# A change to a kernel

A Trainium2 kernel in Tile for eight cores. Each change is traced through the code before it is run; then its result is given, and at the end why.

## The inputs

From the reference program:

~~~python
D_MODEL = 1024
BATCH = 1
SEQ = 512
DEPTH = 1
D_MIX = D_MODEL
C_CONV = D_MIX // 4
C_POOL = D_MIX // 4
C_ATTN = D_MIX - C_CONV - C_POOL
DIFF_HEADS = 4
DIFF_HEAD_DIM = C_ATTN // (2 * DIFF_HEADS)
CONV_WIDTH = 31
POOL_WINDOWS = (2, 4, 8, 16)
POOL_GROUP = C_POOL // len(POOL_WINDOWS)
N_IN = 2 * C_CONV + C_POOL + 3 * C_ATTN
N_EXPERT_GROUPS = 4
EXPERTS_PER_GROUP = 4
N_EXPERTS = N_EXPERT_GROUPS * EXPERTS_PER_GROUP
D_EXPERT = D_MODEL // 4
MOE_TOP_K = 2
ATTN_BLOCK = 128
NORM_EPS = 1e-6
kernel_name = "hymba_conv_pool_diffattn_hmoe"
_drawn_inputs = setup_float32
def setup_float32(seed: int = 0) -> dict:
    key = jax.random.key(0)
    ks = iter(jax.random.split(key, 40))
    L = DEPTH
    def nrm(shape, scale):
        return jax.random.normal(next(ks), shape, jnp.float32) * scale
    def gain(shape):
        return 1.0 + nrm(shape, 0.02)
    return {
        "x": nrm((BATCH, SEQ, D_MODEL), 1.0),
        "attn_norm_g": gain((L, D_MODEL)),
        "w_in": nrm((L, D_MODEL, N_IN), D_MODEL ** -0.5),
        "conv_w": nrm((L, CONV_WIDTH, C_CONV), CONV_WIDTH ** -0.5),
        "conv_b": nrm((L, C_CONV), 0.02),
        "conv_ln_g": gain((L, C_CONV)),
        "conv_ln_b": nrm((L, C_CONV), 0.02),
        "conv_pw_w": nrm((L, C_CONV, C_CONV), C_CONV ** -0.5),
        "conv_pw_b": nrm((L, C_CONV), 0.02),
        "pool_w": nrm((L, len(POOL_WINDOWS), POOL_GROUP, POOL_GROUP), POOL_GROUP ** -0.5),
        "pool_scale": gain((L, C_POOL)),
        "q_norm_g": gain((L, DIFF_HEAD_DIM)),
        "k_norm_g": gain((L, DIFF_HEAD_DIM)),
        "lambda_q1": nrm((L, DIFF_HEAD_DIM), 0.1),
        "lambda_k1": nrm((L, DIFF_HEAD_DIM), 0.1),
        "lambda_q2": nrm((L, DIFF_HEAD_DIM), 0.1),
        "lambda_k2": nrm((L, DIFF_HEAD_DIM), 0.1),
        "attn_sub_norm_g": gain((L, 2 * DIFF_HEAD_DIM)),
        "w_out": nrm((L, D_MIX, D_MODEL), D_MIX ** -0.5),
        "ffn_norm_g": gain((L, D_MODEL)),
        "router_g_w": nrm((L, D_MODEL, N_EXPERT_GROUPS), D_MODEL ** -0.5),
        "router_g_b": nrm((L, N_EXPERT_GROUPS), 0.01),
        "router_e_w": nrm((L, D_MODEL, N_EXPERTS), D_MODEL ** -0.5),
        "router_e_b": nrm((L, N_EXPERTS), 0.01),
        "w_gate": nrm((L, N_EXPERTS, D_MODEL, D_EXPERT), D_MODEL ** -0.5),
        "w_up": nrm((L, N_EXPERTS, D_MODEL, D_EXPERT), D_MODEL ** -0.5),
        "w_down": nrm((L, N_EXPERTS, D_EXPERT, D_MODEL), D_EXPERT ** -0.5),
    }
def setup_float32(seed=0):
    import zlib
    import numpy as np
    out = dict(_drawn_inputs(seed))
    spreads = {}
    factors = {'conv_b': 4.198,
     'conv_ln_g': 26.146,
     'conv_ln_b': 25.375,
     'conv_pw_b': 18.929,
     'pool_scale': 21.121,
     'q_norm_g': 5.093,
     'k_norm_g': 4.612,
     'lambda_k1': 2.715,
     'attn_sub_norm_g': 17.171,
     'router_g_b': 64.0,
     'router_e_b': 54.403,
     'ffn_norm_g': 7.729}
    for name, (base, spread) in spreads.items():
        noise = np.random.default_rng([zlib.crc32(name.encode()), seed]).standard_normal(out[name].shape)
        drawn = base * np.exp(spread * noise) if base else spread * noise
        out[name] = __import__('jax').numpy.asarray(drawn.astype(out[name].dtype))
    for name, factor in factors.items():
        out[name] = (out[name] * factor).astype(out[name].dtype)
    return out
def setup_inputs():
    return {k: jnp.asarray(v).astype(jnp.bfloat16) for k, v in setup_float32(0).items()}
~~~

## The kernel

This version passes the check below. Parts that the changes do not touch are left out, as marked.

~~~python
import numpy as np
import ml_dtypes
import concourse.bass as bass
from concourse import mybir
BF = mybir.dt.bfloat16
F32 = mybir.dt.float32
FR = mybir.dt.float32r
AF = mybir.ActivationFunctionType
ALU = mybir.AluOpType
AX = mybir.AxisListType
ET = mybir.EngineType
EPS = 1e-6
NEG = -1.0e30
MESH = ("core_a", "core_b", "hbm")
def input_shard_spec():
    return {
        "w_gate": (None, MESH, None, None),
        "w_up": (None, MESH, None, None),
        "w_down": (None, MESH, None, None),
    }
def _core_constants():
    c = np.zeros((8, 128, 132), np.float32)
# ... lines 23 to 41 left out
def _sum_selectors():
    s = np.zeros((128, 4, 64), np.float32)
    for R in range(8):
        for i in range(16):
            for j in range(4):
                s[R * 16 + i, j, 16 * j + i] = 1.0
    return s.astype(ml_dtypes.bfloat16)
CHUNKS = ((0, 256), (256, 256), (512, 256), (768, 128), (896, 128))
def kernel(tc, ins, outs):
# ... lines 51 to 56 left out
    GROUPS = [list(range(8))]
# ... lines 58 to 61 left out
    ):
        def psum(tag, bufs, dtype=F32, shape=None):
            return pp.tile(shape or [128, 512], dtype, name=tag, tag=tag, bufs=bufs)
        def split(name, shape, src, eng=None):
            hi = sb.tile(shape, BF, name=name + "_h")
            lo = sb.tile(shape, BF, name=name + "_l")
            nc.scalar.copy(hi[:], src)
            (eng or nc.vector).tensor_tensor(lo[:], src, hi[:], ALU.subtract)
            return hi, lo
        early = tc.sbuf_pool(name="ea", bufs=1)
        ea = early.__enter__()
        x_sb = [ea.tile([128, 1024], BF, name=f"x{i}") for i in range(4)]
        wqkv = ea.tile([128, 8, 256], BF, name="wqkv")
        wcp = sb.tile([128, 8, 768], BF, name="wcp")
        x_own = sb.tile([128, 1024], BF, name="x_own")
        ident = sb.tile([128, 128], BF, name="ident")
        identf = sb.tile([128, 128], F32, name="identf")
        cst = sb.tile([128, 132], F32, name="cst")
        va = sb.tile([128, 128], BF, name="va")
        vb = sb.tile([128, 128], BF, name="vb")
        vec = sb.tile([128, 128], BF, name="vec")
        sgate = sb.tile([16, 256], BF, name="sgate")
        sel = sb.tile([128, 4, 64], BF, name="sel")
        w_out = sb.tile([128, 8, 1024], BF, name="w_out")
        w_pw = sb.tile([128, 2, 256], BF, name="w_pw")
        w_pool = sb.tile([128, 2, 128], BF, name="w_pool")
        wr = sb.tile([128, 8, 20], BF, name="wr")
        wrf = ea.tile([128, 8, 20], F32, name="wrf")
        wrh = sb.tile([128, 8, 20], BF, name="wrh")
        wrl = sb.tile([128, 8, 20], BF, name="wrl")
        rb = sb.tile([64, 20], BF, name="rb")
        wg = [sb.tile([128, 8, 256], BF, name=f"wg{e}") for e in range(2)]
        wu = [sb.tile([128, 8, 256], BF, name=f"wu{e}") for e in range(2)]
        e1_out = sb.tile([128, 8, 64], F32, name="e1_out")
        hfa = [sb.tile([128, 8, 4, 64], BF, name=f"hfa{i}") for i in range(2)]
        nla = sb.tile([128, 8, 64], F32, name="nla")
        gat = sb.tile([16, 8, 64], BF, name="gat")
        rs = [sb.tile([128, 4, w], BF, name=f"rs{c}") for c, (_, w) in enumerate(CHUNKS)]
        fin = [sb.tile([64, 8, 256], BF, name=f"fin{c}") for c in range(4)]
# ... lines 101 to 103 left out
        warm = sb.tile([128, 512], BF, name="warm")
# ... lines 105 to 109 left out
        nc.vector.memset(w_pool[:], 0.0)
        nc.gpsimd.memset(ident[:], 0.0)
        nc.gpsimd.affine_select(out=ident[:], in_=ident[:], pattern=[[-1, 128]], compare_op=ALU.not_equal, fill=1.0, base=0, channel_multiplier=1)
        nc.sync.dma_start(out=va[0:8, :], in_=ins["attn_norm_g"][0].rearrange("(k p) -> k p", p=128))
        nc.sync.dma_start(out=x_sb[0][:], in_=x[0, 0:128, :])
        apid = nc.scalar.partition_id()
        nc.scalar.dma_start(out=wqkv[:, :, 0:64], in_=wv[:, :, bass.ds(apid * 64 + 768, 64)])
        nc.scalar.dma_start(out=wqkv[:, :, 64:128], in_=wv[:, :, bass.ds(apid * 64 + 1280, 64)])
        nc.scalar.preload_act_table_set("natural_log_exp_and_others")
        for i in range(1, 4):
            nc.sync.dma_start(out=x_sb[i][:], in_=x[0, 128 * i:128 * i + 128, :])
        pid = nc.sync.partition_id()
        nc.sync.dma_start(out=wqkv[:, :, 128:256], in_=wv[:, :, bass.ds((pid // 2) * 128 + 1792, 128)])
        nc.sync.dma_start(out=vb[8:9, 0:64], in_=ins["q_norm_g"][0:1, :])
        nc.sync.dma_start(out=vb[8:9, 64:128], in_=ins["k_norm_g"][0:1, :])
        for n, nm in enumerate(("lambda_q1", "lambda_k1", "lambda_q2", "lambda_k2")):
            nc.sync.dma_start(out=vb[9 + n:10 + n, 0:64], in_=ins[nm][0:1, :])
        nc.sync.dma_start(out=cst[:], in_=cst_d[bass.ds(pid, 1), :, :].rearrange("o p k -> (o p) k"))
        nc.sync.dma_start(out=vec[16:78, :], in_=ins["conv_w"][0].rearrange("j (h p) -> (j h) p", p=128))
        def vec2(at, nm):
            nc.sync.dma_start(out=vec[at:at + 2, :], in_=ins[nm][0].rearrange("(k p) -> k p", p=128))
        def out_half(half):
            nc.sync.dma_start(out=w_out[:, 4 * half:4 * half + 4, :], in_=ins["w_out"][0, 512 * half:512 * half + 512, :].rearrange("(k p) n -> p k n", p=128))
        def pool_group(g):
            o = (g % 2) * 64
            nc.sync.dma_start(out=w_pool[o:o + 64, g // 2, o:o + 64], in_=ins["pool_w"][0, g, :, :])
        vec2(86, "pool_scale")
        nc.sync.dma_start(out=vec[88:89, :], in_=ins["attn_sub_norm_g"][0:1, :])
        nc.sync.dma_start(out=wcp[:], in_=wv[:, :, 0:768])
        nc.sync.dma_start(out=vec[8:16, :], in_=ins["ffn_norm_g"][0].rearrange("(k p) -> k p", p=128))
        vec2(78, "conv_b")
        vec2(80, "conv_ln_g")
        vec2(82, "conv_ln_b")
        vec2(84, "conv_pw_b")
        out_half(1)
        nc.sync.dma_start(out=x_own[0:64, :], in_=x[0, bass.ds(pid * 64, 64), :])
        pool_group(0)
        pool_group(1)
        out_half(0)
        pool_group(2)
        pool_group(3)
        nc.sync.dma_start(out=w_pw[:], in_=ins["conv_pw_w"][0].rearrange("(k p) n -> p k n", p=128))
        nc.sync.dma_start(out=wr[:, :, 0:4], in_=ins["router_g_w"][0].rearrange("(k p) n -> p k n", p=128))
        nc.sync.dma_start(out=wr[:, :, 4:20], in_=ins["router_e_w"][0].rearrange("(k p) n -> p k n", p=128))
        nc.sync.dma_start(out=rb[:, 0:4], in_=ins["router_g_b"][0, :].partition_broadcast(64))
        nc.sync.dma_start(out=rb[:, 4:20], in_=ins["router_e_b"][0, :].partition_broadcast(64))
        nc.sync.dma_start(out=sgate[:], in_=sg_d[bass.ds(pid, 1), :, :].rearrange("o p k -> (o p) k"))
        nc.sync.dma_start(out=sel[:], in_=sel_d[:, :, :])
        def late_loads():
            for t in wg + wu:
                nc.vector.memset(t[:, 0, 0:1], 0.0)
            for e in range(2):
                nc.sync.dma_start(out=wg[e][:], in_=ins["w_gate"][0, e].rearrange("(k p) n -> p k n", p=128))
                nc.sync.dma_start(out=wu[e][:], in_=ins["w_up"][0, e].rearrange("(k p) n -> p k n", p=128))
        tabs = ea.tile([128, 512], F32, name="tabs")
        epst = sb.tile([128, 1], F32, name="epst")
        ones_bf = sb.tile([128, 128], BF, name="ones_bf")
        ones_f = sb.tile([128, 128], F32, name="ones_f")
        eps64 = sb.tile([128, 2, 128], BF, name="eps64")
        epsf = sb.tile([128, 128], F32, name="epsf")
        blkr = sb.tile([128, 128], FR, name="blkr")
        ones_r = sb.tile([128, 128], FR, name="ones_r")
        identc = sb.tile([128, 128], F32, name="identc")
        blk = sb.tile([128, 128], F32, name="blk")
        shift = sb.tile([128, 128], BF, name="shift")
        xT = sb.tile([128, 8, 544], BF, name="xT")
        gA = sb.tile([128, 8], F32, name="gA")
        gB = sb.tile([128, 16], F32, name="gB")
        vecT = sb.tile([128, 128], F32, name="vecT")
        wh = ea.tile([128, 8, 256], BF, name="wh")
        wl = ea.tile([128, 8, 256], BF, name="wl")
        wf = ea.tile([128, 8, 128], F32, name="wf")
        st = sb.tile([128, 5, 4], F32, name="st")
        d1 = ea.tile([128, 544], FR, name="d1")
        dg = ea.tile([128, 512], BF, name="dg")
        eps2 = sb.tile([128, 1], F32, name="eps2")
        v_sb = ea.tile([128, 4, 128], FR, name="v_sb")
        qh = ea.tile([128, 512], BF, name="qh")
        ql = ea.tile([128, 512], BF, name="ql")
        kh = ea.tile([128, 2, 2, 256], BF, name="kh")
        o_sb = sb.tile([128, 512], F32, name="o_sb")
        hw = ea.tile([128, 8, 96], F32, name="hw")
        rown = sb.tile([128, 96], F32, name="rown")
        cw = sb.tile([128, 62], BF, name="cw")
        diag = [sb.tile([128, 31, 128], BF, name=f"diag{h}") for h in range(2)]
        p0 = ea.tile([128, 2, 96], F32, name="p0")
        sA = ea.tile([128, 2, 96], F32, name="sA")
        sB = ea.tile([128, 2, 96], F32, name="sB")
        sC = ea.tile([128, 2, 96], F32, name="sC")
        sD = ea.tile([128, 2, 96], F32, name="sD")
        dsum = sb.tile([128, 2, 64], F32, name="dsum")
        hTo = [sb.tile([128, 8, 96], BF, name=f"hTo{q}") for q in range(2)]
        cen = sb.tile([128, 256], FR, name="cen")
        cenf = sb.tile([128, 256], F32, name="cenf")
        yb = sb.tile([128, 2, 64], FR, name="yb")
        xc, ec, mixP = (sb.tile([128, 2, 64], F32, name=n) for n in ("xc", "ec", "mixP"))
        xq = sb.tile([128, 2, 64], BF, name="xq")
        rl = sb.tile([128, 64], F32, name="rl")
        oa = sb.tile([128, 4, 64], F32, name="oa")
        oq = sb.tile([128, 4, 64], BF, name="oq")
        ol = sb.tile([128, 256], F32, name="ol")
        mixA = sb.tile([128, 4, 64], F32, name="mixA")
        mixA2 = [sb.tile([128, 4, 64], BF, name=f"mixA{q}") for q in range(2)]
        mixP2 = [sb.tile([128, 2, 64], BF, name=f"mixP{q}") for q in range(2)]
        mixC2 = [sb.tile([128, 2, 64], BF, name=f"mixC{q}") for q in range(2)]
        sc = sb.tile([128, 2, 64], FR, name="sc")
        w_pwr = sb.tile([128, 2, 256], FR, name="w_pwr")
        dpl = [sb.tile([128, 2, 64], BF, name=f"dpl{q}") for q in range(2)]
        gpid = nc.gpsimd.partition_id()
        tpid = nc.tensor.partition_id()
        with tc.collective(
            replica_groups=GROUPS,
            shared_outs=[e1_out[:], hfa[0][:], hfa[1][:], gat[:], nla[:]] + [r[:] for r in rs] + [f[:] for f in fin],
            sems=5 + 2 * len(CHUNKS),
        ) as cc:
            sm = cc.sems
            def send(at, dst, src, **pat):
                inc = cc.remote_dma_broadcast_einops(dst, src, remote_sem=sm[at], **pat)
                cc.wait_inc(sm[at], inc, acquire=[dst])
            qk = [None, None]
            zv = psum("acc", 1)
            oT = None
            def cols(t, n, w):
                return t.rearrange("p (k o) -> p k o", o=1).to_broadcast([128, n, w])
            trs = {}
            def xpose(i):
                trs[i] = psum("tr", 2, BF, [128, 8, 128])
                for k in range(8):
                    nc.tensor.transpose(trs[i][:, k, :], x_sb[i][:, 128 * k:128 * k + 128], ident[:])
            def xevac(i):
                nc.vector.tensor_copy(xT[:, :, 32 + 128 * i:160 + 128 * i], trs[i][:])
            def fill(n):
                for _ in range(n):
                    nc.tensor.matmul(fz[:, 0:128], lhsT=warm[:, 0:128], rhs=warm[:, 0:128], start=True, stop=True)
            sqk = diag[1][:, 0:8, :].rearrange("p j n -> p (j n)")
            sqj = diag[0][:, 0:8, :]
            def rowsum_act(i):
                nc.scalar.activation(sqj, x_sb[i][:].rearrange("p (k n) -> p k n", k=8), AF.Square, accum_out=st[:, 1, i:i + 1])
            def rowsum_3():
                nc.vector.tensor_tensor_reduce(sqk, x_sb[3][:], x_sb[3][:], 1.0, 0.0, ALU.mult, ALU.add, st[:, 1, 3:4])
            def rowsum_dve(i):
                nc.vector.tensor_scalar(dg[:, 128 * i:128 * i + 128], identf[:], st[:, 1, i:i + 1], None, op0=ALU.mult)
                nc.vector.tensor_scalar(st[:, 0, i:i + 1], st[:, 1, i:i + 1], 1024.0 * EPS, None, op0=ALU.add)
            def qkproj(h, q, ks):
                if q == 0 and 0 in ks:
                    qk[h] = psum("mm", 3)
                for k in ks:
                    nc.tensor.matmul(qk[h][:, 0:256], lhsT=(wh, wl)[q][:, k, 0:128], rhs=xT[:, k, 32 + 256 * h:288 + 256 * h], start=(k == 0 and q == 0), stop=(k == 7 and q == 1))
            def vproj(q, i, ks=range(8)):
                for k in ks:
                    nc.tensor.matmul(zv[:, 128 * i:128 * i + 128], lhsT=xT[:, k, 32 + 128 * i:160 + 128 * i], rhs=(wh, wl)[q][:, k, 128:256], start=(q == 0 and i == 0 and k == 0), stop=(q == 1 and k == 7), skip_group_check=True)
            def vout():
                nc.vector.tensor_tensor(v_sb[:], zv[:].rearrange("p (i d) -> p i d", i=4), cols(st[:, 2, :], 4, 128), ALU.mult)
            nrm = {}
            def qk_sq(h):
                sq = wk.tile([128, 256], FR, name="sq")
                nc.scalar.activation(sq[:], qk[h][:, 0:256], AF.Square)
                nrm[h] = sq
            def qk_ssm(h):
                ssm = psum("ms", 2)
                for q in range(2):
                    nc.tensor.matmul(ssm[:, 0:256], lhsT=eps64[:, q, :], rhs=dg[:, 256 * h:256 * h + 256], start=(q == 0), stop=False)
                nc.tensor.matmul(ssm[:, 0:256], lhsT=blkr[:], rhs=nrm[h][:], start=False, stop=True)
                rr = wk.tile([128, 256], F32, name="rr")
                nc.scalar.activation(rr[:], ssm[:, 0:256], AF.Ln, bias=eps2[:], scale=1.0 / 64)
                nc.scalar.activation(rr[:], rr[:], AF.Exp, scale=-0.5)
                nrm[h] = rr
            def qk_n(h):
                hs = slice(256 * h, 256 * h + 256)
                qn = wk.tile([128, 256], F32, name="qn")
                nc.vector.scalar_tensor_tensor(qn[:], qk[h][:, 0:256], gB[:, 8:9], nrm[h][:], ALU.mult, ALU.mult)
                nrm[h] = qn
            def qk_hl(h):
                hs = slice(256 * h, 256 * h + 256)
                nc.scalar.copy(qh[:, hs], nrm[h][:])
                nc.vector.tensor_tensor(ql[:, hs], nrm[h][:], qh[:, hs], ALU.subtract)
            ks_p = {}
            def qk_shift(h):
                hs = slice(256 * h, 256 * h + 256)
                ksp = psum("ms", 2)
                nc.tensor.matmul(ksp[:, 0:256], lhsT=shift[:], rhs=qh[:, hs], start=True, stop=True)
                nc.tensor.matmul(ksp[:, 256:512], lhsT=shift[:], rhs=ql[:, hs], start=True, stop=True, skip_group_check=True)
                ks_p[h] = ksp
            def qk_k(h):
                nc.scalar.copy(kh[:, :, h, :], ks_p[h][:].rearrange("p (q t) -> p q t", q=2))
            def vrstd():
                nc.scalar.activation(st[:, 2, :], st[:, 0, :], AF.Ln, scale=1.0 / 1024)
                nc.scalar.activation(st[:, 2, :], st[:, 2, :], AF.Exp, scale=-0.5)
            def diag_rows(i):
                nc.scalar.activation(d1[:, 32 + 128 * i:160 + 128 * i], identf[:], AF.Copy, scale=st[:, 0, i:i + 1])
            att = {}
            def att_s(i):
                n = 128 * (i + 1)
                S = psum("mm", 3)
                khf = kh[:].rearrange("p q h t -> p q (h t)")
                qs = slice(128 * i, 128 * i + 128)
                nc.tensor.matmul(S[:, 0:n], lhsT=qh[:, qs], rhs=khf[:, 0, 0:n], start=True, stop=False)
                nc.tensor.matmul(S[:, 0:n], lhsT=qh[:, qs], rhs=khf[:, 1, 0:n], start=False, stop=False)
                nc.tensor.matmul(S[:, 0:n], lhsT=ql[:, qs], rhs=khf[:, 0, 0:n], start=False, stop=True)
                att[i] = S
            def att_m(i):
                n = 128 * (i + 1)
                ss = att[i]
                mx = wk.tile([128, 4], F32, name="mx", bufs=4)
                nc.vector.tensor_tensor_reduce(ss[:, 0:n], att[i][:, 0:n], tabs[:, 512 - n:512], 1.0, 3.0e38, ALU.add, ALU.min, mx[:, 0:1])
                att[i] = (ss, mx)
            def att_p(i):
                n = 128 * (i + 1)
                ss, mx = att[i]
                P = ea.tile([128, n], FR, name=f"P{i}")
                nc.scalar.activation(P[:, 0:n], ss[:, 0:n], AF.Exp, bias=mx[:, 0:1], scale=-1.0, accum_out=mx[:, 1:2])
                att[i] = (P, mx)
            def att_d(i):
                P, mx = att[i]
                D = ea.tile([128, 128], FR, name=f"D{i}")
                nc.vector.reciprocal(mx[:, 2:3], mx[:, 1:2])
                nc.vector.tensor_scalar(D[:], identc[:], mx[:, 2:3], None, op0=ALU.mult)
                att[i] = (P, D)
            def att_t(i):
                P, D = att[i]
                tp = [psum("tr", 2, F32, [128, 4, 128])]
                if i == 3:
                    tp.append(psum("mm", 3, F32, [128, 4, 128]))
                for b in range(i + 1):
                    nc.tensor.matmul(tp[b // 2 if i == 3 else 0][:, b, :], lhsT=P[:, 128 * b:128 * b + 128], rhs=D[:], start=True, stop=True, skip_group_check=True)
                att[i] = tp
            pT = ea.tile([128, 4, 512], FR, name="pT")
            def att_e(i):
                tp = att[i]
                to = lambda b, n: pT[:, b:b + n, 128 * i:128 * i + 128]
                if i < 2:
                    nc.vector.tensor_copy(to(0, i + 1), tp[0][:, 0:i + 1, :])
                elif i == 2:
                    nc.scalar.copy(to(0, 3), tp[0][:, 0:3, :])
                else:
                    nc.scalar.copy(to(0, 2), tp[0][:, 0:2, :])
                    nc.vector.tensor_copy(to(2, 2), tp[1][:, 2:4, :])
            def att_o(half):
                o = oT[half]
                for b in range(2 * half + 2):
                    at = max(128 * b, 256 * half)
                    nc.tensor.matmul(o[:, at - 256 * half:256], lhsT=v_sb[:, b, :], rhs=pT[:, b, at:256 * half + 256], start=(b == 0), stop=(b == 2 * half + 1), skip_group_check=True)
            lp = sb.tile([128, 2], F32, name="lp")
            le = sb.tile([128, 2], F32, name="le")
            coef = sb.tile([128, 1], F32, name="coef")
            subg = sb.tile([128, 1], F32, name="subg")
            uc = {}
            def conv_h():
                nc.gpsimd.tensor_tensor(hw[:], xT[:, :, bass.ds(gpid * 64, 96)], cols(gA[:], 8, 96), ALU.mult)
                nc.gpsimd.tensor_copy(hTo[0][:], hw[:])
                nc.gpsimd.tensor_tensor(hTo[1][:], hw[:], hTo[0][:], ALU.subtract)
            def conv_vec():
                vpt = psum("ms", 2, BF, [128, 1024])
                nc.tensor.transpose(vpt[:, 0:128], vec[:], ident[:])
                nc.vector.tensor_copy(vecT[:], vpt[:, 0:128])
                nc.vector.tensor_copy(cw[:], vecT[:, 16:78])
            def conv_diag(h, js):
                n = len(js)
                src = cw[:].rearrange("p (j h) -> p j h", h=2)[:, js[0]:js[0] + n, h:h + 1].to_broadcast([128, n, 128])
                nc.gpsimd.affine_select(out=diag[h][:, js[0]:js[0] + n, :], in_=src, pattern=[[0, n], [-1, 128]], compare_op=ALU.is_equal, fill=0.0, base=0, channel_multiplier=1)
            def conv_rstd():
                msx = psum("ms", 2)
                nc.tensor.matmul(msx[:, 0:96], lhsT=ones_r[:], rhs=d1[:, bass.ds(tpid * 64, 96)], start=True, stop=True)
                uc["msx"] = msx
            def rown_act():
                nc.scalar.activation(rown[:], uc["msx"][:, 0:96], AF.Ln, scale=1.0 / 1024)
                nc.scalar.activation(rown[:], rown[:], AF.Exp, scale=-0.5)
            def conv_ag(t, ks=range(8)):
                nm = "ag" if t > 1 else "av"
                if t % 2 == 0 and 0 in ks:
                    uc[nm] = psum("mm", 3)
                o = 96 * t
                for k in ks:
                    for q in range(2):
                        nc.tensor.matmul(uc[nm][:, o:o + 96], lhsT=wcp[:, k, 128 * t:128 * t + 128], rhs=hTo[q][:, k, :], start=(t % 2 == 0 and k == 0 and q == 0), stop=(k == 7 and q == 1), skip_group_check=True)
            def conv_pp(t):
                if t == 0:
                    uc["pp"] = psum("mm", 3)
                for k in range(8):
                    for q in range(2):
                        nc.tensor.matmul(uc["pp"][:, 96 * t + 16:96 * t + 96], lhsT=wcp[:, k, 512 + 128 * t:640 + 128 * t], rhs=hTo[q][:, k, 16:96], start=(t == 0 and k == 0 and q == 0), stop=(k == 7 and q == 1), skip_group_check=True)
            def rb3(n):
                return rown[:].rearrange("p (o t) -> p o t", o=1).to_broadcast([128, n, 96])
            agn = ea.tile([128, 2, 96], F32, name="agn")
            eg = ea.tile([128, 2, 96], F32, name="eg")
            uf = ea.tile([128, 2, 96], F32, name="uf")
            u = [sb.tile([128, 2, 96], BF, name=f"u{q}") for q in range(2)]
            def conv_sig():
                gv = uc["ag"][:, 192:384].rearrange("p (a t) -> p a t", a=2)
                nc.vector.tensor_tensor(agn[:], gv, rb3(2), ALU.mult)
                nc.vector.tensor_scalar(eg[:], agn[:], -43.0, None, op0=ALU.max)
                nc.scalar.activation(eg[:], eg[:], AF.Exp, scale=-1.0)
                nc.scalar.activation(eg[:], eg[:], AF.Ln, bias=1.0)
                nc.scalar.activation(eg[:], eg[:], AF.Exp, scale=-1.0)
            def conv_sig2():
                nc.vector.tensor_tensor(eg[:], eg[:], rb3(2), ALU.mult)
            ov = e1_out[:].rearrange("p (h m) t -> p h m t", m=2)
            ta = [sb.tile([128, 64], F32, name=f"ta{q}") for q in range(2)]
            def conv_taps_dve(js):
                for j in js:
                    w1 = vecT[:, 17 + 2 * j:18 + 2 * j]
                    if j < 2:
                        nc.vector.tensor_scalar(ta[j][:], uf[:, 1, 2 + j:66 + j], w1, vecT[:, 79:80] if j == 0 else None, op0=ALU.mult, **({"op1": ALU.add} if j == 0 else {}))
                    else:
                        nc.vector.scalar_tensor_tensor(ta[j % 2][:], uf[:, 1, 2 + j:66 + j], w1, ta[j % 2][:], ALU.mult, ALU.add)
            def conv_u():
                nc.vector.tensor_tensor(uf[:], uc["av"][:, 0:192].rearrange("p (a t) -> p a t", a=2), eg[:], ALU.mult)
                nc.scalar.copy(u[0][:], uf[:])
                conv_taps_dve(range(0, 2))
                nc.vector.tensor_tensor(u[1][:], uf[:], u[0][:], ALU.subtract)
            NDT = 10
            def conv_taps(t, js=range(31), qs=range(2)):
                if 0 in qs:
                    uc[f"cp{t}"] = psum("mm", 3)
                cp = uc[f"cp{t}"]
                for q in qs:
                    for j in js:
                        nc.tensor.matmul(cp[:, 0:64], lhsT=diag[t][:, j, :], rhs=u[q][:, t, 2 + j:66 + j], start=(j == js[0] and q == 0), stop=(j == 30 and q == 1), skip_group_check=True)
            def centre(s2):
                if s2 == 0:
                    uc["xcp"] = psum("ms", 2)
                for t in range(2):
                    nc.tensor.matmul(uc["xcp"][:, 64 * t:64 * t + 64], lhsT=cen[:, (t != s2) * 128:(t != s2) * 128 + 128], rhs=yb[:, s2, :], start=(t == 0 and s2 == 0), stop=(s2 == 1), skip_group_check=True)
            with tc.manual_schedule(engines={ET.PE, ET.Activation, ET.DVE, ET.Pool}):
                wps = psum("mm", 3)
                for _ in range(8):
                    nc.tensor.matmul(wps[:], lhsT=warm[:, 0:128], rhs=warm[:], start=True, stop=True)
                nc.vector.memset(epst[:], EPS)
                nc.vector.memset(eps2[:], EPS * EPS)
                nc.vector.memset(ones_bf[:], 1.0)
                nc.vector.memset(ones_f[:], 1.0)
                nc.vector.memset(epsf[:], EPS / 16)
                nc.vector.tensor_copy(eps64[:, 0, :], epsf[:])
                nc.vector.tensor_tensor(eps64[:, 1, :], epsf[:], eps64[:, 0, :], ALU.subtract)
                nc.vector.memset(cenf[:, 128:256], -1.0 / 256)
                nc.vector.memset(blk[:], 0.0)
                nc.vector.memset(blk[0:64, 0:64], 1.0)
                nc.vector.memset(blk[64:128, 64:128], 1.0)
                nc.vector.tensor_copy(blkr[:], blk[:])
                nc.vector.tensor_copy(ones_r[:], ones_f[:])
                nc.vector.memset(xT[:, :, 0:32], 0.0)
                nc.vector.tensor_scalar(d1[:, 0:32], ones_f[:, 0:32], 1.0 / 128, None, op0=ALU.mult)
                nc.vector.memset(shift[:], 0.0)
                nc.vector.tensor_copy(identf[:], ident[:])
                nc.vector.tensor_scalar(shift[:, 0:64], identf[:, 64:128], -0.125, None, op0=ALU.mult)
                nc.vector.tensor_scalar(cenf[:, 0:128], identf[:], 1.0, -1.0 / 256, op0=ALU.mult, op1=ALU.add)
                nc.gpsimd.iota(tabs[:], pattern=[[-1, 512]], base=384, channel_multiplier=1, allow_small_or_imprecise_dtypes=True)
                nc.gpsimd.affine_select(out=tabs[:], in_=tabs[:], pattern=[[-1, 512]], compare_op=ALU.is_ge, fill=-NEG, base=384, channel_multiplier=1)
                vps = psum("ms", 2, BF, [128, 1024])
                nc.tensor.transpose(vps[:, 0:128], va[:], ident[:])
                nc.vector.tensor_copy(gA[:], vps[:, 0:8])
                xpose(0)
                xevac(0)
                rowsum_act(0)
                rowsum_act(1)
                def w_hi(k):
                    if k < 6:
                        nc.scalar.activation(wh[:, k, 0:128], wqkv[:, k, 0:128], AF.Copy, scale=gA[:, k:k + 1])
                def w_lo(k):
                    nc.vector.scalar_tensor_tensor(wl[:, k, 0:128], wqkv[:, k, 0:128], gA[:, k:k + 1], wh[:, k, 0:128], ALU.mult, ALU.subtract)
                for k in range(8):
                    w_hi(k)
                nc.gpsimd.tensor_tensor(wf[:, 6:8, :], wqkv[:, 6:8, 0:128], cols(gA[:, 6:8], 2, 128), ALU.mult)
                nc.gpsimd.tensor_copy(wh[:, 6:8, 0:128], wf[:, 6:8, :])
                nc.gpsimd.tensor_tensor(wl[:, 6:8, 0:128], wf[:, 6:8, :], wh[:, 6:8, 0:128], ALU.subtract)
                xpose(1)
                xevac(1)
                xpose(2)
                w_lo(0)
                w_lo(1)
                xevac(2)
                xpose(3)
                rowsum_act(2)
                for k in range(2, 6):
                    w_lo(k)
                xevac(3)
                nc.gpsimd.tensor_tensor(wf[:], wqkv[:, :, 128:256], cols(gA[:], 8, 128), ALU.mult)
                nc.gpsimd.tensor_copy(wh[:, :, 128:256], wf[:])
                nc.gpsimd.tensor_tensor(wl[:, :, 128:256], wf[:], wh[:, :, 128:256], ALU.subtract)
                conv_h()
                qkproj(0, 0, range(0, 8))
                qkproj(0, 1, range(0, 8))
                rowsum_dve(0)
                rowsum_dve(1)
                rowsum_3()
                qk_sq(0)
                qkproj(1, 0, range(0, 3))
                qk_ssm(0)
                vpb = psum("ms", 2, BF, [128, 1024])
                nc.tensor.transpose(vpb[:, 0:128], vb[:], ident[:])
                nc.vector.tensor_copy(gB[:], vpb[:, 0:16])
                nc.vector.tensor_tensor(lp[:, 0:1], gB[:, 9:10], gB[:, 10:11], ALU.mult)
                nc.vector.tensor_tensor(lp[:, 1:2], gB[:, 11:12], gB[:, 12:13], ALU.mult)
                qk_n(0)
                rowsum_dve(2)
                rowsum_dve(3)
                qkproj(1, 0, range(3, 8))
                qkproj(1, 1, range(0, 8))
                qk_sq(1)
                qk_hl(0)
                nc.vector.tensor_copy(cen[:], cenf[:])
                nc.vector.tensor_scalar(tabs[:], tabs[:], cst[:, 0:1], None, op0=ALU.mult)
                vproj(0, 0)
                qk_ssm(1)
# ... lines 514 to 517 left out
                lps = psum("ms", 2)
                nc.tensor.matmul(lps[:, 0:2], lhsT=ones_f[:], rhs=lp[:], start=True, stop=True)
                qk_hl(1)
                vproj(0, 2)
                att_s(0)
                att_s(1)
                att_m(0)
                att_m(1)
                vproj(0, 3, range(0, 4))
                qk_shift(1)
                vproj(0, 3, range(4, 8))
                nc.scalar.activation(le[:], lps[:, 0:2], AF.Exp)
                for i in range(3):
                    diag_rows(i)
                qk_k(1)
                nc.vector.scalar_tensor_tensor(coef[:], le[:, 0:1], 0.2, le[:, 1:2], ALU.add, ALU.subtract)
                nc.vector.scalar_tensor_tensor(coef[:], coef[:], cst[:, 2:3], cst[:, 1:2], ALU.mult, ALU.add)
                nc.vector.tensor_scalar(identc[:], identf[:], coef[:], None, op0=ALU.mult)
                vproj(1, 0)
                conv_vec()
                nc.vector.tensor_scalar(subg[:], vecT[:, 88:89], 0.8, None, op0=ALU.mult)
                for js in (range(0, 16), range(16, 31)):
                    conv_diag(0, js)
                conv_diag(1, range(NDT, 31))
                nc.gpsimd.tensor_copy(w_pwr[:], w_pw[:])
                att_s(2)
                att_p(0)
                att_p(1)
                vrstd()
                diag_rows(3)
                att_m(2)
                att_d(0)
                att_s(3)
                conv_rstd()
                att_p(2)
# ... lines 553 to 589 left out
                nc.vector.tensor_tensor(p0[:, :, 16:96], uc["pp"][:, 0:192].rearrange("p (a t) -> p a t", a=2)[:, :, 16:96], rown[:, 16:96].rearrange("p (o t) -> p o t", o=1).to_broadcast([128, 2, 80]), ALU.mult)
                nc.gpsimd.tensor_tensor(sA[:, :, 18:96], p0[:, :, 18:96], p0[:, :, 17:95], ALU.add)
                nc.gpsimd.tensor_tensor(sB[:, :, 20:96], sA[:, :, 20:96], sA[:, :, 18:94], ALU.add)
                nc.gpsimd.tensor_tensor(sC[:, 1, 24:96], sB[:, 1, 24:96], sB[:, 1, 20:92], ALU.add)
                nc.gpsimd.tensor_tensor(sD[64:128, 1, 32:96], sC[64:128, 1, 32:96], sC[64:128, 1, 24:88], ALU.add)
                icn = cst[:, 4:132].rearrange("p (a b) -> p a b", a=2)
                nc.gpsimd.tensor_tensor(dsum[0:64, 0, :], sA[0:64, 0, 32:96], icn[0:64, 0, :], ALU.mult)
# ... lines 597 to 605 left out
                def x1(k):
                    return x1v[k // 4][:, k % 4, :]
                def mix_out(m, hl, at, qs=range(2)):
                    for k, q in ((k, q) for q in qs for k in range(8)):
                        nc.tensor.matmul(x1(k), lhsT=w_out[:, m, 128 * k:128 * k + 128], rhs=hl[q][:, at, :], start=False, stop=False, skip_group_check=True)
                nc.vector.tensor_tensor(oa[:], ov[:, :, 0, :], ov[:, :, 1, :], ALU.add)
                nc.scalar.activation(oq[:], oa[:], AF.Square)
                conv_taps_dve(range(2, NDT))
                nc.vector.tensor_tensor(ta[0][:], ta[0][:], ta[1][:], ALU.add)
                conv_taps(0, qs=(0,))
                conv_taps(0, range(0, 16), (1,))
# ... lines 617 to 622 left out
                nc.scalar.copy(mixA2[0][:], mixA[:])
                nc.vector.tensor_scalar(yb[:, 0, :], uc["cp0"][:, 0:64], vecT[:, 78:79], None, op0=ALU.add)
                conv_taps(1, range(NDT, 31))
                nc.vector.tensor_tensor(yb[:, 1, :], uc["cp1"][:, 0:64], ta[0][:], ALU.add)
                nc.vector.tensor_tensor(mixA2[1][:], mixA[:], mixA2[0][:], ALU.subtract)
                centre(0)
# ... lines 629 to 638 left out
                for t in range(2):
                    for q in range(2):
                        nc.tensor.matmul(ypp[:, 64 * t:64 * t + 64], lhsT=w_pool[:, t, :], rhs=dpl[q][:, t, :], start=(t == 0 and q == 0), stop=(q == 1), skip_group_check=True)
                mix_out(4, mixA2, 0, qs=(1,))
                mix_out(5, mixA2, 1)
                nc.scalar.activation(rl[:], vp[:, 0:64], AF.Ln, bias=epst[:], scale=1.0 / 256)
                nc.scalar.activation(rl[:], rl[:], AF.Exp, scale=-0.5)
                for t in range(2):
                    nc.vector.tensor_scalar(xc[:, t, :], xcv[:, t, :], vecT[:, 80 + t:81 + t], None, op0=ALU.mult)
                nc.vector.tensor_tensor(mixP[:], ypp[:, 0:128].rearrange("p (a b) -> p a b", a=2), cols(vecT[:, 86:88], 2, 64), ALU.mult)
                nc.gpsimd.tensor_copy(mixP2[0][:], mixP[:])
# ... lines 650 to 663 left out
                for t in range(2):
                    nc.vector.scalar_tensor_tensor(sc[:, t, :], xc[:, t, :], vecT[:, 82 + t:83 + t], ec[:, t, :], ALU.add, ALU.mult)
                pwp = [psum("ms", 2), psum("mm", 3)]
                for k in range(2):
                    for t in range(2):
                        nc.tensor.matmul(pwp[t][:, 0:64], lhsT=w_pwr[:, k, 128 * t:128 * t + 128], rhs=sc[:, k, :], start=(k == 0), stop=(k == 1))
                nc.scalar.activation(mixC2[0][:, 0, :], pwp[0][:, 0:64], AF.Identity, bias=vecT[:, 84:85])
                nc.vector.tensor_scalar(mixC2[0][:, 1, :], pwp[1][:, 0:64], vecT[:, 85:86], None, op0=ALU.add)
                for t in (0, 1):
                    nc.vector.scalar_tensor_tensor(mixC2[1][:, t, :], pwp[t][:, 0:64], vecT[:, 84 + t:85 + t], mixC2[0][:, t, :], ALU.add, ALU.subtract)
                mix_out(3, mixP2, 1, qs=(1,))
                for m in range(2):
                    for k in range(8):
                        nc.tensor.matmul(x1(k), lhsT=w_out[:, m, 128 * k:128 * k + 128], rhs=mixC2[0][:, m, :], start=False, stop=False, skip_group_check=True)
                for b in range(2):
                    for m in range(2):
                        for k in range(4 * b, 4 * b + 4):
                            nc.tensor.matmul(x1(k), lhsT=w_out[:, m, 128 * k:128 * k + 128], rhs=mixC2[1][:, m, :], start=False, stop=(m == 1), skip_group_check=True)
            early.__exit__(None, None, None)
            late = tc.sbuf_pool(name="la", bufs=1)
            la = late.__enter__()
            wd = [la.tile([128, 2, 1024], BF, name=f"wd{e}") for e in range(2)]
            for e in range(2):
                nc.sync.dma_start(out=wd[e][:], in_=ins["w_down"][0, e].rearrange("(k p) n -> p k n", p=128))
            keep = tc.manual_schedule(engines={ET.PE, ET.Activation, ET.DVE, ET.Pool})
            keep.__enter__()
            xh = la.tile([128, 8, 64], BF, name="xh")
            xl = la.tile([128, 8, 64], BF, name="xl")
            xsq = [la.tile([128, 4, 64], BF, name=f"xsq{i}") for i in range(2)]
            xg = [sb.tile([128, 4, 64], BF, name=f"xg{i}") for i in range(2)]
# ... lines 694 to 706 left out
            nl = sb.tile([128, 64], F32, name="nl")
            nlc = sb.tile([64, 1], F32, name="nlc")
# ... lines 709 to 715 left out
            def resid():
                for k in range(8):
                    nc.tensor.matmul(fps[k // 4][0:64, 128 * (k % 4):128 * (k % 4) + 128], lhsT=xh[:, k, :], rhs=ident[:], start=(k % 4 == 0), stop=False, skip_group_check=True)
            def logits(n, part, w):
                for k in range(8):
                    nc.tensor.matmul(lg[0:64, 0:20], lhsT=part[:, k, :], rhs=w[:, k, :], start=(n == 0 and k == 0), stop=(n == 2 and k == 7), skip_group_check=True)
            for n, (part, w) in enumerate(((xh, wrh), (xh, wrl), (xl, wrh))):
                if n < 2:
                    logits(n, part, w)
            resid()
            gates = sb.tile([64, 16], BF, name="gates")
            def router():
                lo = sb.tile([64, 20], F32, name="lo")
                nc.vector.scalar_tensor_tensor(lo[:], lg[0:64, 0:20], nlc[:], rb[:], ALU.mult, ALU.add)
                r8 = sb.tile([64, 16], F32, name="r8")
                nc.vector.reduce_max(r8[:, 0:1], lo[:, 0:4], axis=AX.X)
                nc.vector.tensor_scalar(r8[:, 1:2], r8[:, 0:1], -1.0, None, op0=ALU.mult)
                gex = sb.tile([64, 4], F32, name="gex")
                nc.scalar.activation(gex[:], lo[:, 0:4], AF.Exp, bias=r8[:, 1:2], accum_out=r8[:, 2:3])
                pen = sb.tile([64, 4], F32, name="pen")
                nc.vector.tensor_scalar(pen[:], lo[:, 0:4], r8[:, 0:1], NEG, op0=ALU.is_lt, op1=ALU.mult)
                lm = sb.tile([64, 4, 4], F32, name="lm")
                nc.vector.tensor_tensor(lm[:], lo[:, 4:20].rearrange("p (g e) -> p g e", g=4), pen[:].rearrange("p (g o) -> p g o", o=1).to_broadcast([64, 4, 4]), ALU.add)
                lm2 = lm[:].rearrange("p g e -> p (g e)")
                m8 = sb.tile([64, 8], F32, name="m8")
                nc.vector.max(m8[:], lm2)
                nc.vector.tensor_scalar(r8[:, 3:4], m8[:, 0:1], -1.0, None, op0=ALU.mult)
                ee = sb.tile([64, 16], F32, name="ee")
                nc.scalar.activation(ee[:], lm2, AF.Exp, bias=r8[:, 3:4])
                gu = sb.tile([64, 16], F32, name="gu")
                nc.vector.scalar_tensor_tensor(gu[:], lm2, m8[:, 1:2], ee[:], ALU.is_ge, ALU.mult, accum_out=r8[:, 4:5])
                nc.vector.tensor_tensor(r8[:, 5:6], r8[:, 4:5], r8[:, 2:3], ALU.mult)
                nc.vector.reciprocal(r8[:, 6:7], r8[:, 5:6])
                nc.vector.tensor_scalar(gates[:], gu[:], r8[:, 6:7], None, op0=ALU.mult)
            gbc = []
            pend = []
# ... lines 752 to 754 left out
            if True:
                for e in range(2):
                    for ft in range(2):
                        gp = psum("mm", 3)
                        up = psum("mm", 3)
                        early_gate = e == 0 and ft == 0
                        for kk, (w, p), ks in ([(kk, wp, range(4 * kk, 4 * kk + 4)) for kk in range(2) for wp in ((wg, gp), (wu, up))] if early_gate else [(1, wp, range(8)) for wp in ((wg, gp), (wu, up))]):
                            for k in ks:
                                nc.tensor.matmul(p[:], lhsT=w[e][:, k, 128 * ft:128 * ft + 128], rhs=hfa[k // 4][:, :, k % 4, :], start=(k == 0), stop=(k == 7))
                                if early_gate and w is wu and k == 5:
                                    gtp = psum("ms", 2, BF, [128, 8, 128])
                                    nc.tensor.transpose(gtp[0:16, 0, 0:64], gates[:], ident[0:64, 0:64])
                                    gT = sb.tile([16, 64], BF, name="gT")
                                    nc.vector.tensor_copy(gT[:], gtp[0:16, 0, 0:64])
                                    send(3, gat[:], gT[:], repeat="R e t -> S e R t")
                            if early_gate and kk == 0 and w is wg:
                                logits(2, xl, wrh)
                                router()
                            if e == 0 and ft == 1 and w is wg:
                                for q in range(2):
                                    gb = psum("ms", 2)
                                    nc.tensor.matmul(gb[:], lhsT=sgate[:, 128 * q:128 * q + 128], rhs=gat[:].rearrange("e r t -> e (r t)"), start=True, stop=True)
                                    gbps.append(gb)
                        sg = la.tile([128, 512], BF, name="sg", tag="sg", bufs=2)
                        gn = la.tile([128, 512], F32, name="gn", tag="gn", bufs=2)
                        nc.vector.tensor_tensor(gn[:], gp[:], nlf, ALU.mult)
                        nc.scalar.activation(sg[:], gn[:], AF.Silu)
                        for gb in gbps:
                            gs = la.tile([128, 512], BF, name=f"gbc{len(gbc)}")
# ... lines 784 to 786 left out
                        pend.append((e, ft, sg, up))
                        if e == 0 and ft == 0:
                            continue
                        for e_, ft_, sg, up in pend:
                            sgg = la.tile([128, 512], BF, name="sgg", tag="sgg", bufs=2)
                            nc.vector.tensor_tensor(sgg[:], sg[:], gbc[e_][:], ALU.mult)
                            a = la.tile([128, 4, 128], BF, name=f"act{e_}{ft_}")
# ... lines 794 to 798 left out
            def down(c, mid=None):
                at, w = CHUNKS[c]
                ysb = la.tile([128, 4, w], BF, name=f"ysb{w}", tag=f"ysb{w}", bufs=2)
                yps = [psum("mm", 3) for _ in range(2)]
                order = [(n, j) for n in range(4) for j in range(4)] if c == 0 else [(n, j) for j in range(4) for n in range(4)]
                for at_, (n, j) in enumerate(order):
                    if at_ == 4 and mid is not None:
                        collect(mid)
                    nc.tensor.matmul(yps[j // 2][:, w * (j % 2):w * (j % 2) + w], lhsT=act[n][:, j, :], rhs=wd[n // 2][:, n % 2, at:at + w], start=(n == 0 and j % 2 == 0), stop=(n == 3), skip_group_check=True)
                for jj in range(2):
                    eng = nc.vector.tensor_copy if jj else nc.scalar.copy
                    eng(ysb[:, 2 * jj:2 * jj + 2, :], yps[jj][:, 0:2 * w].rearrange("p (a b) -> p a b", a=2))
                send(5 + c, rs[c][:], ysb[:], rearrange="R (S i) j d -> S (R i) j d")
            def collect(c):
                fp = fps[c // 2][0:64, 256 * (c % 2):256 * (c % 2) + 256]
                for r in range(len(CHUNKS)):
                    at, w = CHUNKS[r]
                    if at // 256 == c:
                        for j in range(4):
                            nc.tensor.matmul(fp[:, at % 256:at % 256 + w], lhsT=sel[:, j, :], rhs=rs[r][:, j, :], start=False, stop=(j == 3), skip_group_check=True)
                fo = wk.tile([64, 256], BF, name="fo")
                nc.vector.tensor_copy(fo[:], fp)
                send(5 + len(CHUNKS) + c, fin[c][:], fo[:], repeat="R p d -> S p R d")
                nc.sync.dma_start(out=out[0, :, 256 * c:256 * c + 256].rearrange("(r t) d -> t r d", t=64), in_=fin[c][:])
            down(0)
            down(1)
# ... lines 825 to 827 left out
            for c in range(2, 4):
                collect(c)
            keep.__exit__(None, None, None)
            late.__exit__(None, None, None)
~~~

## The check

Each version is built for the chip and then run in the instruction-level simulator with its race detector on. The run must end, and the outputs must be finite and agree with the reference within bounds. A version can fail by a data race, a semaphore race, a deadlock, NaN or inf, wrong values, a read of memory that it has not written, or a refusal by the build. The simulator fills memory that was never written with NaN and refuses most reads of bytes that still belong to an earlier tile. Tile gives a tile its slot at its first write; tiles of one tag take their slots in the order in which the code first writes them, while other ready work may be reordered; a deadlock over slots is found when the kernel is built. The race detector takes semaphore waits and drains, with what follows from them, as order. Queue order serves between TensorE's matmuls and transposes, except in the row-tile case below; on another engine it does not order a compute instruction's write after an earlier compute instruction's read, whatever the distance. It also counts as data races, when nothing orders them, two engines on one PSUM bank and 32-partition quadrant, reads included; two matmuls from different row tiles of one tiling mode into one bank and quadrant; and two Pool instructions in which different Q7 cores both read or both write the same 16 partitions, the cores being counted from each operand's start partition. A wait on an engine's compute instruction covers its earlier compute instructions. Most reads of SBUF or PSUM bytes last written under another tensor's name are refused, padding included.

## Change 1, to the kernel above

~~~diff
--- before.py
+++ after.py
@@ -116,9 +116,10 @@
         nc.scalar.dma_start(out=wqkv[:, :, 0:64], in_=wv[:, :, bass.ds(apid * 64 + 768, 64)])
         nc.scalar.dma_start(out=wqkv[:, :, 64:128], in_=wv[:, :, bass.ds(apid * 64 + 1280, 64)])
         nc.scalar.preload_act_table_set("natural_log_exp_and_others")
-        for i in range(1, 4):
+        nc.sync.dma_start(out=x_sb[1][:], in_=x[0, 128:256, :])
+        pid = nc.sync.partition_id()
+        for i in range(2, 4):
             nc.sync.dma_start(out=x_sb[i][:], in_=x[0, 128 * i:128 * i + 128, :])
-        pid = nc.sync.partition_id()
         nc.sync.dma_start(out=wqkv[:, :, 128:256], in_=wv[:, :, bass.ds((pid // 2) * 128 + 1792, 128)])
         nc.sync.dma_start(out=vb[8:9, 0:64], in_=ins["q_norm_g"][0:1, :])
         nc.sync.dma_start(out=vb[8:9, 64:128], in_=ins["k_norm_g"][0:1, :])
@@ -432,7 +433,7 @@
                     nc.tensor.matmul(uc["xcp"][:, 64 * t:64 * t + 64], lhsT=cen[:, (t != s2) * 128:(t != s2) * 128 + 128], rhs=yb[:, s2, :], start=(t == 0 and s2 == 0), stop=(s2 == 1), skip_group_check=True)
             with tc.manual_schedule(engines={ET.PE, ET.Activation, ET.DVE, ET.Pool}):
                 wps = psum("mm", 3)
-                for _ in range(8):
+                for _ in range(3):
                     nc.tensor.matmul(wps[:], lhsT=warm[:, 0:128], rhs=warm[:], start=True, stop=True)
                 nc.vector.memset(epst[:], EPS)
                 nc.vector.memset(eps2[:], EPS * EPS)
@@ -441,27 +442,22 @@
                 nc.vector.memset(epsf[:], EPS / 16)
                 nc.vector.tensor_copy(eps64[:, 0, :], epsf[:])
                 nc.vector.tensor_tensor(eps64[:, 1, :], epsf[:], eps64[:, 0, :], ALU.subtract)
-                nc.vector.memset(cenf[:, 128:256], -1.0 / 256)
                 nc.vector.memset(blk[:], 0.0)
                 nc.vector.memset(blk[0:64, 0:64], 1.0)
                 nc.vector.memset(blk[64:128, 64:128], 1.0)
                 nc.vector.tensor_copy(blkr[:], blk[:])
-                nc.vector.tensor_copy(ones_r[:], ones_f[:])
-                nc.vector.memset(xT[:, :, 0:32], 0.0)
-                nc.vector.tensor_scalar(d1[:, 0:32], ones_f[:, 0:32], 1.0 / 128, None, op0=ALU.mult)
-                nc.vector.memset(shift[:], 0.0)
                 nc.vector.tensor_copy(identf[:], ident[:])
-                nc.vector.tensor_scalar(shift[:, 0:64], identf[:, 64:128], -0.125, None, op0=ALU.mult)
-                nc.vector.tensor_scalar(cenf[:, 0:128], identf[:], 1.0, -1.0 / 256, op0=ALU.mult, op1=ALU.add)
                 nc.gpsimd.iota(tabs[:], pattern=[[-1, 512]], base=384, channel_multiplier=1, allow_small_or_imprecise_dtypes=True)
                 nc.gpsimd.affine_select(out=tabs[:], in_=tabs[:], pattern=[[-1, 512]], compare_op=ALU.is_ge, fill=-NEG, base=384, channel_multiplier=1)
+                xpose(0)
+                xevac(0)
+                xpose(1)
                 vps = psum("ms", 2, BF, [128, 1024])
                 nc.tensor.transpose(vps[:, 0:128], va[:], ident[:])
                 nc.vector.tensor_copy(gA[:], vps[:, 0:8])
-                xpose(0)
-                xevac(0)
+                xevac(1)
+                nc.vector.memset(xT[:, :, 0:32], 0.0)
                 rowsum_act(0)
-                rowsum_act(1)
                 def w_hi(k):
                     if k < 6:
                         nc.scalar.activation(wh[:, k, 0:128], wqkv[:, k, 0:128], AF.Copy, scale=gA[:, k:k + 1])
@@ -472,14 +468,14 @@
                 nc.gpsimd.tensor_tensor(wf[:, 6:8, :], wqkv[:, 6:8, 0:128], cols(gA[:, 6:8], 2, 128), ALU.mult)
                 nc.gpsimd.tensor_copy(wh[:, 6:8, 0:128], wf[:, 6:8, :])
                 nc.gpsimd.tensor_tensor(wl[:, 6:8, 0:128], wf[:, 6:8, :], wh[:, 6:8, 0:128], ALU.subtract)
-                xpose(1)
-                xevac(1)
+                qkproj(0, 0, range(0, 4))
                 xpose(2)
                 w_lo(0)
                 w_lo(1)
                 xevac(2)
+                qkproj(0, 0, range(4, 8))
                 xpose(3)
-                rowsum_act(2)
+                rowsum_act(1)
                 for k in range(2, 6):
                     w_lo(k)
                 xevac(3)
@@ -487,12 +483,18 @@
                 nc.gpsimd.tensor_copy(wh[:, :, 128:256], wf[:])
                 nc.gpsimd.tensor_tensor(wl[:, :, 128:256], wf[:], wh[:, :, 128:256], ALU.subtract)
                 conv_h()
-                qkproj(0, 0, range(0, 8))
                 qkproj(0, 1, range(0, 8))
                 rowsum_dve(0)
                 rowsum_dve(1)
                 rowsum_3()
                 qk_sq(0)
+                rowsum_act(2)
+                nc.vector.memset(cenf[:, 128:256], -1.0 / 256)
+                nc.vector.tensor_copy(ones_r[:], ones_f[:])
+                nc.vector.tensor_scalar(d1[:, 0:32], ones_f[:, 0:32], 1.0 / 128, None, op0=ALU.mult)
+                nc.vector.memset(shift[:], 0.0)
+                nc.vector.tensor_scalar(shift[:, 0:64], identf[:, 64:128], -0.125, None, op0=ALU.mult)
+                nc.vector.tensor_scalar(cenf[:, 0:128], identf[:], 1.0, -1.0 / 256, op0=ALU.mult, op1=ALU.add)
                 qkproj(1, 0, range(0, 3))
                 qk_ssm(0)
                 vpb = psum("ms", 2, BF, [128, 1024])
@@ -534,13 +536,13 @@
                 nc.vector.scalar_tensor_tensor(coef[:], coef[:], cst[:, 2:3], cst[:, 1:2], ALU.mult, ALU.add)
                 nc.vector.tensor_scalar(identc[:], identf[:], coef[:], None, op0=ALU.mult)
                 vproj(1, 0)
+                att_s(2)
                 conv_vec()
                 nc.vector.tensor_scalar(subg[:], vecT[:, 88:89], 0.8, None, op0=ALU.mult)
                 for js in (range(0, 16), range(16, 31)):
                     conv_diag(0, js)
                 conv_diag(1, range(NDT, 31))
                 nc.gpsimd.tensor_copy(w_pwr[:], w_pw[:])
-                att_s(2)
                 att_p(0)
                 att_p(1)
                 vrstd()
@@ -761,7 +763,7 @@
                         for kk, (w, p), ks in ([(kk, wp, range(4 * kk, 4 * kk + 4)) for kk in range(2) for wp in ((wg, gp), (wu, up))] if early_gate else [(1, wp, range(8)) for wp in ((wg, gp), (wu, up))]):
                             for k in ks:
                                 nc.tensor.matmul(p[:], lhsT=w[e][:, k, 128 * ft:128 * ft + 128], rhs=hfa[k // 4][:, :, k % 4, :], start=(k == 0), stop=(k == 7))
-                                if early_gate and w is wu and k == 5:
+                                if early_gate and w is wu and k == 7:
                                     gtp = psum("ms", 2, BF, [128, 8, 128])
                                     nc.tensor.transpose(gtp[0:16, 0, 0:64], gates[:], ident[0:64, 0:64])
                                     gT = sb.tile([16, 64], BF, name="gT")
~~~

### Trace

1. Hunks in order.
   - Sync queue: `pid = nc.sync.partition_id()` moves between the `x_sb[1]` and `x_sb[2]` loads.
   - Warm-up matmuls into `wps` (tag mm): 8 becomes 3.
   - DVE preamble: writes of `cenf`, `ones_r`, `d1[:, 0:32]`, `shift` and `xT[:, :, 0:32]` leave it. `xpose(0)`, `xevac(0)`, `xpose(1)` now precede the `va` transpose (ms), and `rowsum_act(1)` leaves.
   - `qkproj(0, 0, ...)` is split into k 0-3 and k 4-7 around `xpose(2)`.
   - `rowsum_act(1)` and `rowsum_act(2)` go later, and the DVE constants other than `xT[:, :, 0:32]` reappear after `qk_sq(0)`.
   - `att_s(2)` (mm) moves ahead of `conv_vec` (ms).
   - The gates transpose fires at k == 7 instead of 5.

2. Sync loads. `range(2, 4)` plus the explicit `x[0, 128:256, :]` still covers tiles 1, 2, 3 once each. `pid` is first used by the `wqkv[:, :, 128:256]` load, after its new place. Closed.

3. Warm-up. `wps` is not read in the printed lines, and each matmul has `start=True, stop=True`. Three of them leave the same slot use, with no value depending on the count.

4. Tag tr, two slots. `trs[0]` and `trs[1]` fill both. `xpose(2)` needs `xevac(0)`, and `xpose(3)` needs `xevac(1)`; both evacuations precede those transposes in code. Could DVE reach `xevac(1)` late because of `gA`? Its preceding `tensor_copy(gA[:], ...)` waits for the `va` transpose, which PE issues after `xpose(1)`; nothing there waits on DVE beyond `xevac(0)`. No cycle.

5. Split projection. The first part, k = 0..3, allocates `qk[0]` because `q == 0 and 0 in ks`; the second, k = 4..7, has no 0 and keeps that tile. Flags: `start` at k=0 only, `stop` at q=1, k=7.
   - rhs is `xT[:, k, 32:288]`, exactly tiles 0 and 1, written by `xevac(0)` and `xevac(1)` earlier.
   - lhsT `wh[:, 0..5]` comes from `w_hi` on ACT, `wh[:, 6:8]` from Pool, both coded before.
   - Do the transposes of `xpose(2)` in mid-group clear its bits? The Trainium skill (PSUM) limits the clear to the bank written; `trs[2]` has a bank of its own and `qk[0]` another. The sum survives.

6. Cycle check there. PE waits on ACT `w_hi`, which waits for `gA`. Pool's `wh[:, 6:8]` waits for `gA` and a DMA. DVE's `w_lo(0)`, `w_lo(1)` wait for ACT and the `wqkv` loads, then `xevac(2)` for `xpose(2)`. `xpose(3)` sits behind k 4..7, which need no later DVE work. Everything drains.

7. Row sums. `rowsum_dve(1)` reads `st[:, 1, 1:2]`; `rowsum_act(1)` is coded before it. `rowsum_act(2)` comes after `qk_sq(0)` and before `rowsum_dve(2)`, which sits after `qk_n(0)`. ACT's order is `qk_sq(0)`, `rowsum_act(2)`, then the Ln of `qk_ssm(0)`; the Square needs only `x_sb[2]`. Its scratch `diag[0][:, 0:8, :]` is written by Pool only in `conv_diag(0, ...)`, much later, and Tile orders that pair.

8. Moved constants, first readers:
   - `xT[:, :, 0:32]` is read by `conv_h` through `bass.ds(gpid * 64, 96)`; the memset still precedes it, after `xevac(1)`.
   - `cenf` is read by `tensor_copy(cen[:], cenf[:])`, after `qk_hl(0)`.
   - `ones_r` and `d1[:, 0:32]` are read by `conv_rstd`; `diag_rows` writes other columns.
   - `shift` is read by `qk_shift`, whose `qh` operand is produced by `qk_hl`, and the printed `qk_hl(0)` follows the writes; the call for h=0 is not printed.
   - `identf`, `blkr`, `eps64` stayed early, ahead of `rowsum_dve(0)` and `qk_ssm(0)`.
   - `memset(shift)` still precedes `shift[:, 0:64]`.

   None is read unwritten.

9. `att_s(2)` earlier. mm sequence: wps, qk0, qk1, S0, S1, S2 in three slots. S2 needs one slot back: qk1's, whose last reader is `qk_n(1)`. That call is in the left-out lines 514-517 or thereabouts, but `qk_hl(1)`, printed before, reads `nrm[1]`, which must already be qn. Operands: `qh[:, 256:384]` and `ql[:, 256:384]` from `qk_hl(1)`, `khf[:, :, 0:384]` from `qk_k(0)` and `qk_k(1)`, all coded earlier. Does ACT before `qk_k(1)` wait for later PE work? Exp of `lps` and `diag_rows(0..2)` need earlier results only. No mm allocation lay in the span crossed, so first-write order holds, and ms order is untouched.

10. Gates transpose. With early_gate, wu runs k 0-3 at kk=0 and 4-7 at kk=1, so k == 7 is hit once. `router()` is called before, at kk == 0 after wg. `gtp` (ms) still precedes the two `gb` tiles, and `send(3, ...)` precedes the `gat` matmuls at ft == 1. No other send lies between k=5 and k=7. The interior of the router is partly left out; its result `gates` is printed.

11. Weighing. No ordering edge is lost, no slot order changes, and each moved write keeps its place before its first reader. The riskiest access is `att_s(2)` taking qk1's mm slot, closed by `qk_hl(1)` standing ahead of it; next is the interrupted `qk[0]` group, closed by the separate tr bank. The forecast is that the version passes.

Verdict before the run: it passes the check (chance of passing: 91 in 100).

### Result

The version passed the check.

## Why change 1 passed

A near version read memory that it had not written, or went out of bounds:

~~~text
concourse.bass_interp.WorkerFailure: Worker process crashed during simulation: 1 (exit code 1)
Worker 1 raised RuntimeError: Attempt to read data for sbuf tensor xT_212 (id: 59) accessed memory that's partially uninitialized
~~~

From that version to this one:

~~~diff
--- before.py
+++ after.py
@@ -457,4 +457,5 @@
                 nc.vector.tensor_copy(gA[:], vps[:, 0:8])
                 xevac(1)
+                nc.vector.memset(xT[:, :, 0:32], 0.0)
                 rowsum_act(0)
                 def w_hi(k):
@@ -491,5 +492,4 @@
                 nc.vector.memset(cenf[:, 128:256], -1.0 / 256)
                 nc.vector.tensor_copy(ones_r[:], ones_f[:])
-                nc.vector.memset(xT[:, :, 0:32], 0.0)
                 nc.vector.tensor_scalar(d1[:, 0:32], ones_f[:, 0:32], 1.0 / 128, None, op0=ALU.mult)
                 nc.vector.memset(shift[:], 0.0)
~~~

The easiest thing to break is the zero padding `xT[:, :, 0:32]`. Only the memset writes those columns; each `xevac(i)` writes from column 32 + 128 * i up. `conv_h` on Pool reads `xT[:, :, bass.ds(gpid * 64, 96)]`, and on the core with `gpid` 0 that is columns 0 to 95, padding included.

The rule comes from the code and the message: a read takes what was written before it in program order, so the write must stand in the code ahead of the read. Tile makes a read wait for an earlier-coded writer, not for a later-coded one; a memset coded after the reader becomes a write that follows it.

In this version `nc.vector.memset(xT[:, :, 0:32], 0.0)` stands right after `xevac(1)`, well ahead of `conv_h()`, so Pool waits for it.

In the near version the memset stood between the `ones_r` copy and the `d1[:, 0:32]` write. That block follows `rowsum_3()` and `qk_sq(0)`, which come after `conv_h()`. The message names `xT_212` as partially uninitialized, which fits: columns 32 to 95 were written, 0 to 31 were not. The message names no instruction, but between the memset's two places `conv_h` is the only call that reads columns below 32, and every line there is printed. The other moved constants have their first readers after the block, so they could move there. What the near version would do on a chip is not run.

The trace in hindsight. The forecast was right. Step 8 decided it: it names `conv_h` with `bass.ds(gpid * 64, 96)` as first reader of the padding and places the memset ahead of it, exactly the line the near version lacks.

Step 9 rested partly on left-out lines: `qk_n(1)` and `qk_k(0)` are not printed, and its mm list "wps, qk0, qk1, S0, S1, S2" assumes no allocation among them. The pass settles that slot doubt, and the similar one in step 8 about `qk_shift(0)`. Step 10 says wrongly that the interior of the router is partly left out: the body of `router()` is printed whole, down to the write of `gates`. What is not printed is the code that writes its input `nlc`, and the change does not touch it.

To carry over. When initialisations move later to shorten an engine's preamble, find each buffer's first reader in code order, including reads at a core-dependent offset such as `bass.ds(gpid * 64, 96)`, where only one core may touch the moved bytes.
